# A change to a kernel

A Trainium2 kernel in raw Bass for eight cores. Each change is traced through the code before it is run; then its result is given, and at the end why.

## The inputs

From the reference program:

~~~python
D_MODEL = 1024
BATCH = 8
SEQ = 2048
DEPTH = 1
DEC_BATCH = 128
DEC_SEQ = 4
PAST_LEN = 16384
HEAD_DIM = 64
A_Q_HEADS = 8
A_KV_HEADS = 2
A_GROUP = A_Q_HEADS // A_KV_HEADS
A_WINDOW = 128
B_DIL = ((128, 1), (512, 4), (2048, 16))
B_SLOTS = 4
B_HEADS = B_SLOTS * len(B_DIL)
BLK = 128
ROPE_THETA = 10000.0
D_FF = ((8 * D_MODEL // 3 + 127) // 128) * 128
CONV_W = 3
ALPHA = (2 * DEPTH) ** 0.25
BETA = (8 * DEPTH) ** -0.25
LN_EPS = 1e-5
NEG = -1e30
SCALE = HEAD_DIM ** -0.5
A_Q = A_Q_HEADS * HEAD_DIM
A_KV = A_KV_HEADS * HEAD_DIM
B_W = B_HEADS * HEAD_DIM
N_PROJ = A_Q + 2 * A_KV + 3 * B_W + 2 * D_MODEL
SPLIT_POINTS = (A_Q, A_Q + A_KV, A_Q + 2 * A_KV, A_Q + 2 * A_KV + B_W,
                A_Q + 2 * A_KV + 2 * B_W, A_Q + 2 * A_KV + 3 * B_W,
                A_Q + 2 * A_KV + 3 * B_W + D_MODEL)
def setup_inputs(seed: int = 0) -> dict:
    key = jax.random.key(seed)
    ks = jax.random.split(key, 20)
    def nrm(k, shape, scale=1.0):
        return jax.random.normal(k, shape, jnp.float32) * scale
    la = min(A_WINDOW, PAST_LEN)
    lb1, lb2, lb3 = (min(w, PAST_LEN) for w, _ in B_DIL)
    bo = B_SLOTS * HEAD_DIM
    return {
        'x_prompt': nrm(ks[0], (BATCH, SEQ, D_MODEL)),
        'x_sample': nrm(ks[1], (DEC_BATCH, DEC_SEQ, D_MODEL)),
        'cache_a': nrm(ks[2], (DEPTH, DEC_BATCH, la, 2, A_KV_HEADS, HEAD_DIM)),
        'cache_b1': nrm(ks[3], (DEPTH, DEC_BATCH, lb1, 2, B_SLOTS, HEAD_DIM)),
        'cache_b2': nrm(ks[4], (DEPTH, DEC_BATCH, lb2, 2, B_SLOTS, HEAD_DIM)),
        'cache_b3': nrm(ks[5], (DEPTH, DEC_BATCH, lb3, 2, B_SLOTS, HEAD_DIM)),
        'state_conv': nrm(ks[6], (DEPTH, DEC_BATCH, CONV_W - 1, D_FF)),
        'w_in': nrm(ks[7], (DEPTH, D_MODEL, N_PROJ), D_MODEL ** -0.5),
        'sink_a': nrm(ks[8], (DEPTH, A_Q_HEADS), 0.5),
        'w_br_a': nrm(ks[9], (DEPTH, A_Q, D_MODEL), A_Q ** -0.5),
        'w_br_b': nrm(ks[10], (DEPTH, bo, D_MODEL), bo ** -0.5),
        'w_o': nrm(ks[11], (DEPTH, D_MODEL, D_MODEL), BETA * D_MODEL ** -0.5),
        'ln1_g': 1.0 + nrm(ks[12], (DEPTH, D_MODEL), 0.02),
        'ln1_b': nrm(ks[13], (DEPTH, D_MODEL), 0.02),
        'w_up': nrm(ks[14], (DEPTH, D_MODEL, 2 * D_FF), D_MODEL ** -0.5),
        'conv_w': nrm(ks[15], (DEPTH, CONV_W, D_FF), CONV_W ** -0.5),
        'conv_b': nrm(ks[16], (DEPTH, D_FF), 0.02),
        'w_down': nrm(ks[17], (DEPTH, D_FF, D_MODEL), BETA * D_FF ** -0.5),
        'ln2_g': 1.0 + nrm(ks[18], (DEPTH, D_MODEL), 0.02),
        'ln2_b': nrm(ks[19], (DEPTH, D_MODEL), 0.02),
    }
~~~

## The kernel

This version passes the check below. Parts that the changes do not touch are left out, as marked.

~~~python
from contextlib import ExitStack
import numpy as np
import concourse.bass as bass
import concourse.mybir as mybir
from concourse.bass_utils import run_bass_kernel_spmd
F32 = mybir.dt.float32
BF16 = mybir.dt.bfloat16
AF = mybir.ActivationFunctionType
ALU = mybir.AluOpType
AX = mybir.AxisListType
MUL, ADD = ALU.mult, ALU.add
NCORES = 8
D = 1024
SEQ = 2048
NB = SEQ // 128
NS = 16
TS = 4
NTS = NS * TS
NT = SEQ + NTS
PAST = 16384
DFF = 2816
NJ = DFF // 128
ALPHA = float(2.0 ** 0.25)
SCALE = 0.125
EPS = 1e-5
class Arena:
    def __init__(self, t, nbytes):
        self.t = t
        self.nbytes = nbytes
        self.off = 0
    def at(self, off):
        self.off = off
# ... lines 33 to 89 left out
IN_SPECS = [
# ... lines 91 to 98 left out
OUT_SPECS = [
# ... lines 100 to 106 left out
def build():
    nc = bass.Bass("TRN2", target_bir_lowering=False)
    K = Shared()
    K.nc = nc
    K.I = {n: nc.dram_tensor(n, s, F32, kind="ExternalInput").ap() for n, s in IN_SPECS}
    K.O = {n: nc.dram_tensor(n, s, F32, kind="ExternalOutput").ap() for n, s in OUT_SPECS}
    K.h_scr = nc.dram_tensor("h_scr", [NT, D], F32).ap()
    with ExitStack() as st:
        K.sem = lambda name: st.enter_context(nc.semaphore(name))
        ARENA_BYTES = 206 * 1024
        K.arena_t = st.enter_context(nc.sbuf_tensor("arena", [128, ARENA_BYTES // 2], BF16))
        K.A = Arena(K.arena_t, ARENA_BYTES)
        sb = lambda name, shape, dt: st.enter_context(nc.sbuf_tensor(name, shape, dt))
        K.ident = sb("ident_sb", [128, 128], F32)
        K.idb = sb("idb", [128, 128], BF16)
        PS = st.enter_context(nc.psum_tensor("psum", [128, 4096], F32))
        K.PS = PS
        K.bank = lambda b, n=512, o=0, p0=0, p1=128: PS[p0:p1, b * 512 + o:b * 512 + o + n]
        K.bank_bf = lambda b: PS[:, b * 512:(b + 1) * 512].bitcast(BF16)
        K.o_scr = nc.dram_tensor("o_scr", [3, SEQ, 264], F32).ap()
        K.d_os = [K.sem("d_os%d" % q) for q in range(4)]
# ... lines 128 to 132 left out
        A = K.A
# ... lines 134 to 141 left out
        K.OFF_OBT = (A.off + 63) // 64 * 64
        K.obT = A.alloc([2, NT], BF16)
        K.OFF_P2T = A.off
        K.KA = A.alloc([NS, 128], BF16)
# ... lines 146 to 188 left out
            def _(sp):
                sample[0](sp)
                mixing[0](sp)
            @block.gpsimd
            def _(pool):
                sample[1](pool)
                mixing[1](pool)
            @block.tensor
            def _(pe):
                sample[2](pe)
                mixing[2](pe)
            @block.vector
            def _(dve):
                sample[3](dve)
                mixing[3](dve)
            @block.scalar
            def _(act):
                sample[4](act)
                mixing[4](act)
    return nc
def front(K):
    nc, A, I, O, PS, bank, bank_bf, idb = K.nc, K.A, K.I, K.O, K.PS, K.bank, K.bank_bf, K.idb
    oaT = K.oaT
    NSB = 2
    A.at(0)
    xT = A.alloc([8, NT], BF16)
    WN = A.alloc([8, 1536], BF16)
    WD = [A.alloc([8, 768], BF16) for _ in range(2)]
    QKN = [A.alloc([9, 128], BF16) for _ in range(4)]
# ... lines 218 to 224 left out
    VN = A.alloc([6, 6, 65], BF16)
# ... lines 226 to 232 left out
    P = [A.alloc([1, 1024], BF16) for _ in range(2)]
    PT = [A.alloc([8, 128], BF16) for _ in range(2)]
# ... lines 235 to 237 left out
    MQ = A.alloc([1, 256], BF16)
# ... lines 239 to 245 left out
    def job(kind, i):
# ... lines 247 to 260 left out
        else:
# ... lines 262 to 275 left out
            if dst is not None:
                jb["outs"] = [(dst[:, 0:256], 0, 256), (dst[:, 256:512], 256, 256)]
                jb["out_k"] = [(0, 256, 256, 0)]
                jb["out_v"] = [(1, 0, 256, 256)]
        jobs.append(jb)
        if kind == "N":
            jb["units"] = [("A", i, 0), ("A", i, 1), ("G0", i, 0)]
# ... lines 283 to 297 left out
    NJB = len(jobs)
# ... lines 299 to 302 left out
    LAG = 3
    for j in range(NJB + LAG):
# ... lines 305 to 312 left out
        for q, u in enumerate(us):
            sl[q].update(unit=len(units), moves=True)
            units.append(u)
        for q in ps:
            sl[min(q, n - 1)]["pieces"].append((j, q))
        for q, e in enumerate(rs):
            sl[max(0, n - len(rs) + q)]["extras"].append(e)
        for q, e in enumerate(xs):
            sl[min(q, n - 1)]["extras"].append(e)
        slots.extend(sl)
    NU = len(units)
    slots += [dict(unit=None, moves=True, pieces=[], extras=[], old=[None, None, None]) for _ in range(3)]
    slots.append(dict(unit=None, moves=False, pieces=[], extras=[], old=[None, None, None]))
    line = [None, None, None]
    for q, sl in enumerate(slots):
        if sl["moves"]:
# ... lines 329 to 331 left out
            if k is not None and units[k][0] == "A" and units[k][2] == 1:
                slots[q + 1]["extras"].append(("T", units[k][1], 0))
    GB = [0, 1, 6, 7]
    use, n_use = {}, 0
    def add_use(key):
        use[key] = len(use)
    add_use(("X", 0, 0))
    for sl in slots:
# ... lines 340 to 345 left out
        for e in sl["extras"]:
            add_use(e)
    keys = list(use)
    n_p, n_r, n_v, piece_at, rope_at, v_at = 0, 0, 0, {}, {}, {}
    for j, jb in enumerate(jobs):
# ... lines 351 to 360 left out
    for j, jb in enumerate(jobs):
        rope_done.append(rope_done[-1] + sum(1 for p in jb["pieces"] if p[2]))
    ko_upto, ko_before = [], []
    for j, jb in enumerate(jobs):
        for q in range(len(jb["pieces"])):
            if (j, q) in rope_at:
                ko_upto.append((ko_upto[-1] if ko_upto else 0) + sum(1 for o in jb["out_k"] if o[0] == q))
    ko_before = [0, 0] + ko_upto[:-2]
    outs_j = [j for j, jb in enumerate(jobs) if jb["outs"]]
# ... lines 370 to 403 left out
    def t_done(e, key):
        eng, n = emptied[key]
        e.wait_ge({"VP": v_P, "VO": v_O, "S": a_T}[eng], n)
    def t_free(e, key):
        u = use[key]
        if u >= 4:
            old = keys[u - 4]
            if old[0] == "M":
                if old[1:] in rope_at:
                    e.wait_ge(v_rp, rope_at[old[1:]] + 1)
                if old[1:] in v_at:
                    e.wait_ge(a_v, v_at[old[1:]])
            else:
                t_done(e, old)
    def turned(e, key):
        e.wait_ge(p_T, n_T[key])
    def t_bank(key):
        return bank_bf(GB[use[key] % 4])
    def w_bank(key, n, o=0, p0=0, p1=128):
        return bank(GB[use[key] % 4], n, o, p0, p1)
    def x_src(pos):
        tb = xorder[pos]
        return I["xp"][tb * 128:(tb + 1) * 128, :] if tb < NB else I["xs"][:, :]
    def x_rows(pos):
        return 128 if xorder[pos] < NB else NTS
    def has_prev(k):
        kind, i, _ = units[k]
        return (kind in ("A", "G0") and i > 0) or (kind == "G1" and i >= 4)
    def u_jobs(k):
        kind, i, _ = units[k]
        name = {"A": "N", "G0": "N", "G1": "D4", "G2": "D16"}[kind]
        return [where[(name, i)]] + ([where[(name, i - (4 if kind == "G1" else 1))]] if has_prev(k) else [])
    def qk(k, c, wh):
        kind, i, cp = units[k]
        back = 0 if not wh else (4 if kind == "G1" else 1)
        T = {"A": QKN[(i - back) % 4], "G0": QKN[(i - back) % 4], "G1": QK4[(i - back) % 8], "G2": QK16[i % 4]}[kind]
        if wh is None:
            return T[:, {"A": 2 * cp, "G0": 5, "G1": 0, "G2": 0}[kind] + c, :]
        return T[:, {"A": 4, "G0": 7 + c, "G1": 2 + c, "G2": 2 + c}[kind], :]
    def val(k, c, jh, wh):
        kind, i, cp = units[k]
        if kind == "A":
            return VN[:, (i - wh) % 6, jh, :]
        if kind == "G0":
            return VN[:, (i - wh) % 6, 2 + 2 * c + jh, :]
        if kind == "G1":
            return V4[:, (i - 4 * wh) % 10, 2 * c + jh, :]
        return V16[:, i % 5, 2 * c + jh, :]
    def width(k):
        return 256 if has_prev(k) else 128
    def s_bank(k, jh):
        return 2 + 2 * (k % NSB) + jh
    def scr_rows(k):
        kind, i, _ = units[k]
        if kind == "G0":
            return K.o_scr[0][i * 128:(i + 1) * 128, :]
        if kind == "G1":
            return K.o_scr[1].rearrange("(m p r) c -> m r p c", p=128, r=4)[i // 4, i % 4]
        return K.o_scr[2].rearrange("(p r) c -> r p c", r=16)[i]
    with nc.Block() as block:
        @block.sync
        def _(sp):
            def load_rope(j):
                if j >= 4:
                    sp.wait_ge(v_rp, rope_done[j - 3])
                sp.dma_start(out=rope[j % 4][:, 0, :], in_=I["rope"][:, jobs[j]["ti"], :, :].rearrange("p a b -> p (a b)")).then_inc(d_rp[j % 4], 16)
# ... lines 470 to 492 left out
            def load_x(pos):
                if pos >= 2:
                    turned(pool, ("X", pos - 2, 0))
                pool.dma_start(out=xbf[pos % 2][0:x_rows(pos), 0, :], in_=x_src(pos)).then_inc(d_x[pos % 2], 16)
            def load_w(q):
                if q < 3:
                    pool.dma_start(out=WN[:, :, q * 512:(q + 1) * 512], in_=I["wN"].rearrange("(kc p) n -> p kc n", p=128)[:, :, q * 512:(q + 1) * 512]).then_inc(d_W[q], 16)
                else:
                    pool.dma_start(out=WD[q - 3][:, :, :], in_=I["wD"].rearrange("(kc p) n -> p kc n", p=128)[:, :, (q - 3) * 768:(q - 2) * 768]).then_inc(d_W[q], 16)
            def load_key(dst, i, sem):
                src = I["cb2"] if i < NS else I["cb3"]
                pool.dma_start(out=dst[:, :, :], in_=src[i % NS].rearrange("(m r) c -> m r c", r=(4 if i < NS else 16))[:, 0:4, 0:256]).then_inc(sem, 16)
# ... lines 505 to 568 left out
            def turn_x(pos):
                key, n = ("X", pos, 0), x_rows(pos)
                pe.wait_ge(d_x[pos % 2], 16 * (pos // 2 + 1))
                t_free(pe, key)
                for kc in range(8):
                    ins = pe.transpose(t_bank(key)[:, kc * 128:kc * 128 + n], xbf[pos % 2][0:n, 0, kc * 128:(kc + 1) * 128], idb[0:n, 0:n])
                ins.then_inc(p_T, 1)
            def turn_r(j, q):
                jb, key = jobs[j], ("R", j, q)
                n, (c0, nch) = jb["n"], jb["R"][q]
                pe.wait_ge(o_rb, rope_done[j + 1])
                t_free(pe, key)
                for h in range(nch):
                    ins = pe.transpose(t_bank(key)[:, h * 128:h * 128 + n], Rb[j % 2][0:n, 0, (c0 + h) * 128:(c0 + h + 1) * 128], idb[0:n, 0:n])
                ins.then_inc(p_T, 1)
            def turn_o(b):
                key = ("T", b, 0)
                pe.wait_ge(o_on, 2 * b + 2)
                t_free(pe, key)
                for c in range(4):
                    ins = pe.transpose(t_bank(key)[:, c * 128:(c + 1) * 128], On[b % 2][:, c, :], idb[:, :])
                ins.then_inc(p_T, 1)
            def piece(j, q):
                jb, key = jobs[j], ("M", j, q)
                n, (c0, nn, nr) = jb["n"], jb["pieces"][q]
                t_done(pe, ("X", xorder.index(jb["xn"]), 0))
                pe.wait_ge(d_W[jb["dW"][q]], 16)
                t_free(pe, key)
                for kc in range(8):
                    ins = pe.matmul(w_bank(key, nn, 0, 0, n), jb["x"](kc), jb["W"][:, kc, c0:c0 + nn], start=(kc == 0), stop=(kc == 7))
                ins.then_inc(p_m, 1)
# ... lines 600 to 617 left out
            def turn_p(k):
                key, w = ("P", k, 0), width(k)
                pe.wait_ge(a_ex, k + 1)
                t_free(pe, key)
                for s in range(4 * w // 128):
                    ins = pe.transpose(t_bank(key)[:, s * 128:(s + 1) * 128], P[k % 2][:, 0, s * 128:(s + 1) * 128], idb[:, :])
                ins.then_inc(p_T, 1)
            def values(k):
                key, nw = ("O", k, 0), width(k) // 128
                t_done(pe, ("P", k, 0))
                for j in u_jobs(k):
                    pe.wait_ge(a_v, v_at[(j, len(jobs[j]["pieces"]) - 1)])
                t_free(pe, key)
                for c in range(2):
                    for jh in range(2):
                        for wh in range(nw):
                            ins = pe.matmul(w_bank(key, 65, (2 * c + jh) * 65), PT[k % 2][:, (jh * 2 + c) * nw + wh, :], val(k, c, jh, wh),
                                            start=(wh == 0), stop=(wh == nw - 1))
                ins.then_inc(p_T, 1)
# ... lines 637 to 655 left out
        def _(dve):
            def largest(k):
                w = width(k)
                S = PS[:, s_bank(k, 0) * 512:s_bank(k, 0) * 512 + 1024].rearrange("p (j x) -> p j x", j=2)[:, :, 0:2 * w].rearrange("p j (c s) -> p j c s", c=2)
                dve.wait_ge(p_S, k + 1)
                if k >= 1:
                    dve.wait_ge(v_nm, k)
                dve.tensor_reduce(out=mx[:, 0, :].rearrange("p (j c) -> p j c", j=2), in_=S, axis=AX.X, op=ALU.max, negate=True).then_inc(v_mx, 1)
# ... lines 664 to 677 left out
            def empty_p(k):
                key, ns = ("P", k, 0), 4 * width(k) // 128
                turned(dve, key)
                dve.tensor_copy(out=PT[k % 2][:, 0:ns, :], in_=t_bank(key).rearrange("p (a b) -> p a b", b=128)[:, 0:ns, :]).then_inc(v_P, 1)
# ... lines 682 to 699 left out
            def empty_o(k):
                key = ("O", k, 0)
                turned(dve, key)
                dve.tensor_copy(out=Os[n_b[k] % 4][:, 0, 0:260], in_=w_bank(key, 260)).then_inc(v_O, 1)
            def denominator(k):
                x = n_a[k]
                t_done(dve, ("O", k, 0))
                dve.wait_ge(a_es, x + 1)
                if x >= 2:
                    dve.wait_ge(o_on, x - 1)
                dve.tensor_tensor(out=dn[x % 2][:, 0, :].rearrange("p (c j) -> p c j", c=2), in0=Ao[x % 2][:, 0, :].rearrange("p (c j d) -> p c j d", c=2, d=65)[:, :, :, 64],
                                  in1=es[x % 2][:, 0, :].rearrange("p (j c) -> p c j", j=2), op=ADD).then_inc(v_dn, 1)
            def invert(k):
                x = n_a[k]
                dve.wait_ge(v_dn, 2 * x + 1)
                dve.reciprocal(out=dn[x % 2][:, 0, :], in_=dn[x % 2][:, 0, :]).then_inc(v_dn, 1)
# ... lines 716 to 737 left out
            def empty_x(pos):
                key = ("X", pos, 0)
                turned(act, key)
                act.copy(out=xT[:, 0:8, xorder[pos] * 128:xorder[pos] * 128 + x_rows(pos)],
                         in_=t_bank(key).rearrange("p (a b) -> p a b", b=128)[:, :, 0:x_rows(pos)]).then_inc(a_T, 1)
# ... lines 743 to 758 left out
            def empty_o(k):
                x = n_a[k]
                turned(act, ("O", k, 0))
                if x >= 2:
                    act.wait_ge(o_on, x - 1)
                act.copy(out=Ao[x % 2][:, 0, :], in_=w_bank(("O", k, 0), 260)).then_inc(a_T, 1)
# ... lines 765 to 780 left out
            def empty_r(j, q):
                jb, key = jobs[j], ("R", j, q)
                c0, nch = jb["R"][q]
                turned(act, key)
                act.copy(out=jb["T"][:, c0:c0 + nch, :], in_=t_bank(key).rearrange("p (a b) -> p a b", b=128)[:, 0:nch, 0:jb["n"]]).then_inc(a_T, 1)
# ... lines 786 to 793 left out
                        copy_v(j, q)
                for kind, a, q in sl["extras"]:
                    if kind == "X":
                        empty_x(a)
                    elif kind == "R":
                        empty_r(a, q)
                    else:
                        turned(act, ("T", a, 0))
                        act.copy(out=oaT[:, 0:4, a * 128:(a + 1) * 128], in_=t_bank(("T", a, 0)).rearrange("p (a b) -> p a b", b=128)[:, 0:4, :]).then_inc(a_T, 1)
def attn_sample(K):
    nc, A, I, bank, bank_bf, PS = K.nc, K.A, K.I, K.bank, K.bank_bf, K.PS
    idb, QS, VS, oaT, obT = K.idb, K.QS, K.VS, K.oaT, K.obT
    KR, NX1 = K.KR, K.NX1
    Kx, smb, sinkr = K.Kx, K.smb, K.sinkr
    KA, K0, Kd = K.KA, K.K0, K.Kd
    A.at(K.OFF_P2T + K.KEYS_BYTES)
    Qsp = A.alloc([10, NS, 32], BF16)
    Qd = A.alloc([10, 128], BF16)
    Pb = A.alloc([2, 1344], BF16)
    Pa = A.alloc([4, 192], F32)
    Pab = A.alloc([4, 192], BF16)
    nsink = A.alloc([1, 4], F32)
    nmA = A.alloc([1, 4], F32)
    esA = A.alloc([1, 4], F32)
    deA = A.alloc([1, 4], F32)
    nmB = A.alloc([1, 2], F32)
    deB = A.alloc([1, 2], F32)
    ob = [A.alloc([2, 256], BF16) for _ in range(2)]
    gm = [A.alloc([2, 4], F32) for _ in range(2)]
    ge = [A.alloc([6, 4], F32) for _ in range(2)]
    gw = [A.alloc([6, 4], F32) for _ in range(2)]
    gd = A.alloc([2, 4], F32)
    assert A.off <= K.OFF_V
    A.at(K.OFF_XT_END)
    Om = [A.alloc([6, 264], F32) for _ in range(2)]
    Sb = A.alloc([2, 1344], F32)
    assert A.off <= 57 * 1024
    VA, V0, Vd, PTa, PTb, VR = K.VA, K.V0, K.Vd, K.PTa, K.PTb, K.VR
    MD, MC, MN = smb[:, 0, 0:512], smb[:, 0, 512:704], smb[:, 0, 704:768]
    qch = [0, 1, 2, 3, 5, 6, 9, 10, 13, 14]
    kch = [4, 4, 4, 4, 7, 8, 11, 12, 15, 16]
    uses = [("A", list(range(0, 8))), ("A", list(range(8, 16)))] + [("g0", list(range(q, q + 4))) for q in range(0, NS, 4)]
    uses += [("g1", [n]) for n in range(NS)] + [("g2", [n]) for n in range(NS)]
    U_A, U_0, U_1, U_2 = 2, 6, 22, 38
    order, emptied, use, n_e = [], [], {}, {"V": 0, "S": 0}
    for u in range(U_2):
        order.append(("K", u))
        if u >= 8 and u % 4 == 0:
            order.append(("M", (u - 8) // 4))
    for key in order:
        eng = "V" if key[0] == "M" or key[1] % 2 == 0 else "S"
        n_e[eng] += 1
        use[key] = len(emptied)
        emptied.append((eng, n_e[eng]))
    NT_ = len(order)
    s_new = lambda pc: {4: bank(4, 64, 256), 5: bank(4, 64, 320), 6: bank(4, 64, 384), 7: bank(4, 64, 448),
                        8: bank(3, 64, 384), 9: bank(3, 64, 448)}[pc]
    s_A = lambda pc, n=192, o=0: bank(2 + pc // 2, n, (pc % 2) * 192 + o)
    d_bank = {("g1", 0): 0, ("g1", 1): 1, ("g2", 0): 5, ("g2", 1): 2}
    def key_place(i):
        return Kx[i] if i < NX1 else Kd[(i - NX1) % KR]
    def spread(pc):
        base = Qsp[:, pc, 0:4, 0:8]
        return bass.AP(tensor=base.tensor, offset=base.offset, ap=[base.ap[0], [32, 4], [136, 4], [1, 8]])
    d_om = [K.sem("d_om%d" % q) for q in range(2)]
    v_gm, v_gs, a_gx, v_g, o_g, v_ob = K.sem("s_vgm"), K.sem("s_vgs"), K.sem("s_agx"), K.sem("s_vg"), K.sem("s_og"), K.sem("s_vob")
    d_m = K.d_m
    d_ka, d_k0, d_kd = K.d_ka, K.d_k0, K.d_kd
    d_va, d_vd = K.d_va, K.d_vd
    o_qz, v_qz, o_qs, a_qs, v_qs = K.sem("o_qz"), K.sem("v_qz"), K.sem("o_qs"), K.sem("a_qs"), K.sem("v_qs")
    p_kt, v_kt, a_kt, p_sc, p_new = K.sem("p_kt"), K.sem("v_kt"), K.sem("a_kt"), K.sem("p_sc"), K.sem("p_new")
    v_nA, a_eA, v_pA = K.sem("v_nA"), K.sem("a_eA"), K.sem("v_pA")
    v_sb, a_sb, v_nB, a_eB, v_rB, v_pB, a_pB = K.sem("v_sb"), K.sem("a_sb"), K.sem("v_nB"), K.sem("a_eB"), K.sem("v_rB"), K.sem("v_pB"), K.sem("a_pB")
    p_pt, v_pt, a_pt = K.sem("p_pt"), K.sem("v_pt"), K.sem("a_pt")
    K.p_pt, K.v_pt, K.a_pt, K.p_sc, K.U_2, K.v_pB, K.a_pB, K.v_ob = p_pt, v_pt, a_pt, p_sc, U_2, v_pB, a_pB, v_ob
    def sync(sp):
        for q in range(4):
            sp.wait_ge(K.d_os[q], 16 * 12)
        for m in range(NB // 2):
            if m >= 2:
                sp.wait_ge(v_ob, 2 * (m - 1))
            for i in range(2):
                b = 2 * m + i
                sp.dma_start(out=Om[m % 2][:, 3 * i:3 * i + 3, :], in_=K.o_scr.rearrange("g n x -> n g x")[b * 128:(b + 1) * 128, :, :]).then_inc(d_om[m % 2], 16)
    def gpsimd(pool):
        pool.memset(Qd[:, :, :], 0.0).then_inc(o_qz, 1)
        pool.wait_ge(o_qz, 1)
        for pc in range(10):
            pool.tensor_copy(out=Qd[0:64, pc, :].rearrange("p (g k j t) -> p g k j t", k=4, j=2, t=4)[:, :, :, 0, :],
                             in_=QS[0:64, qch[pc], :].rearrange("p (k g t) -> p g k t", g=4, t=4)).then_inc(o_qs, 1)
        for ab in range(2):
            pool.dma_start(out=K.Wg0[:, :, ab * 512:(ab + 1) * 512],
                           in_=I["wg"].rearrange("(kc p) n -> p kc n", p=128)[:, :, ab * 1024:ab * 1024 + 512]).then_inc(K.d_wg[0], 16)
        pool.dma_start(out=K.Wbra[:, :, :], in_=I["wbra"].rearrange("(kc p) n -> p kc n", p=128)).then_inc(K.d_wbr, 16)
        pool.dma_start(out=K.Wbrb[:, :, :], in_=I["wbrb"].rearrange("(kc p) n -> p kc n", p=128)).then_inc(K.d_wbr, 16)
        def load_k(i):
            pool.wait_ge(p_sc, U_0 + i - KR + 1)
            src = I["cb2"] if i < NS else I["cb3"]
            pool.dma_start(out=Kd[(i - NX1) % KR][:, :, :],
                           in_=src[i % NS].rearrange("(m r) c -> m r c", r=(4 if i < NS else 16))[:, 0:4, 0:256]).then_inc(d_kd[(i - NX1) % KR], 16)
        def merge(m):
            o = Om[m % 2]
            oh = o[:, :, 0:260].rearrange("p x (h d) -> p x h d", d=65)
            pool.wait_ge(v_g, 4 * m + 4)
            pool.tensor_tensor(out=oh[:, :, :, 0:64], in0=oh[:, :, :, 0:64], in1=gw[m % 2][:, :, :].unsqueeze(3).to_broadcast([128, 6, 4, 64]), op=MUL).then_inc(o_g, 1)
# ... lines 899 to 912 left out
    def tensor(pe):
        def k_loaded(u):
            g, ns = uses[u]
            if g == "A":
                pe.wait_ge(d_ka, 16)
            elif g == "g0":
                pe.wait_ge(d_k0, 16)
            else:
                i = ns[0] + (NS if g == "g2" else 0)
                if i < NX1:
                    pe.wait_ge(K.d_kx, 16 * NX1)
                else:
                    pe.wait_ge(d_kd[(i - NX1) % KR], 16 * ((i - NX1) // KR + 1))
        def turned(x):
            eng, n = emptied[x]
            pe.wait_ge(v_kt if eng == "V" else a_kt, n)
        def turn(u):
            g, ns = uses[u]
            x = use[("K", u)]
            k_loaded(u)
            if x >= 2:
                turned(x - 2)
            tb = bank_bf(6 + x % 2)
            for s in range(8):
                if g == "A":
                    src = KA[:, ns[s], :]
                elif g == "g0":
                    src = K0[:, ns[s // 2], (s % 2) * 128:(s % 2) * 128 + 128]
                else:
                    i = ns[0] + (NS if g == "g2" else 0)
                    src = key_place(i)[:, s // 2, (s % 2) * 128:(s % 2) * 128 + 128]
                ins = pe.transpose(tb[:, s * 128:(s + 1) * 128], src, idb[:, :])
            ins.then_inc(p_kt, 1)
        def turn_m(m):
            x = use[("M", m)]
            pe.wait_ge(v_ob, 2 * m + 2)
            turned(x - 2)
            for c in range(2):
                for i in range(2):
                    ins = pe.transpose(bank_bf(6 + x % 2)[:, (2 * c + i) * 128:(2 * c + i + 1) * 128], ob[m % 2][:, i, c * 128:(c + 1) * 128], idb[:, :])
            ins.then_inc(p_kt, 1)
        def score(u):
            g, ns = uses[u]
            turned(use[("K", u)])
            if u == 0:
                for h in range(2):
                    pe.matmul(bank(2 + h, 384), idb[:, :], MC.unsqueeze(1).to_broadcast([128, 2, 192]), start=True, stop=True)
            if u == U_A:
                pe.matmul(bank(4, 256), idb[:, :], MC[:, 0:128].unsqueeze(1).to_broadcast([128, 2, 128]), start=True, stop=True)
            if u == U_0 or u == U_1:
                if u == U_1:
                    pe.wait_ge(a_eA, 4)
                for c in range(2):
                    pe.matmul(bank(d_bank[(g, c)]), idb[:, :], MD, start=True, stop=True)
            for n in ns:
                g_, p0 = n % 4, (n % 4) * 32
                if g == "A":
                    for pc in range(4):
                        ins = pe.matmul(s_A(pc, 128)[p0:p0 + 32, :], Qsp[:, pc, n, :], KA[:, n, :],
                                        start=False, stop=True, skip_group_check=True)
                elif g == "g0":
                    for c in range(2):
                        ins = pe.matmul(bank(4, 128, c * 128, p0, p0 + 32), Qsp[:, 4 + c, n, :], K0[:, n, c * 128:(c + 1) * 128],
                                        start=False, stop=True, skip_group_check=True)
                else:
                    i, pc = (n, 6) if g == "g1" else (n + NS, 8)
                    for c in range(2):
                        ins = pe.matmul(bank(d_bank[(g, c)], 512, 0, p0, p0 + 32), Qsp[:, pc + c, n, :], key_place(i)[:, :, c * 128:(c + 1) * 128],
                                        start=False, stop=True, skip_group_check=True)
            ins.then_inc(p_sc, 1)
        turn(0)
        turn(1)
        pe.wait_ge(d_m, 32)
        pe.wait_ge(o_qs, 10)
        pe.wait_ge(a_qs, 10)
        pe.wait_ge(v_qs, 10)
        for pc in range(4, 10):
            pe.matmul(s_new(pc), idb[:, :], MC[:, 128:192] if pc < 6 else MN, start=True, stop=True)
            ins = pe.matmul(s_new(pc), Qd[:, pc, :],
                            QS[:, kch[pc], :], start=False, stop=True, skip_group_check=True)
        ins.then_inc(p_new, 1)
        score(0)
        for pc in range(4):
            ins = pe.matmul(s_A(pc, 64, 128), Qd[:, pc, :], QS[:, kch[pc], :], start=False, stop=True, skip_group_check=True)
        ins.then_inc(p_new, 1)
        for u in range(2, U_2):
            turn(u)
            score(u - 1)
            if u >= 8 and u % 4 == 0:
                turn_m((u - 8) // 4)
        score(U_2 - 1)
        pe.wait_ge(v_pA, 1)
        turned(NT_ - 2)
        for pc in range(4):
            pe.transpose(bank_bf(6)[:, pc * 256:pc * 256 + 128], Pab[:, pc, 0:128], idb[:, :])
            ins = pe.transpose(bank_bf(6)[0:64, pc * 256 + 128:pc * 256 + 256], Pab[:, pc, 128:192], idb[:, :])
        ins.then_inc(p_pt, 1)
        slots = [(c, s) for c in range(2) for s in range(12)]
        for q in range(3):
            if q == 0:
                pe.wait_ge(v_pB, 1)
                turned(NT_ - 1)
            if q == 1:
                pe.wait_ge(a_pB, 1)
                pe.wait_ge(v_pt, 1)
            if q == 2:
                pe.wait_ge(a_pt, 1)
            tb = bank_bf(7 - q % 2)
            for x, (c, s) in enumerate(slots[q * 8:(q + 1) * 8]):
                if s < 9:
                    ins = pe.transpose(tb[:, x * 128:(x + 1) * 128], Pb[:, c, s * 128:(s + 1) * 128], idb[:, :])
                else:
                    ins = pe.transpose(tb[0:64, x * 128:(x + 1) * 128], Pb[:, c, 1152 + (s - 9) * 64:1152 + (s - 8) * 64], idb[:, :])
            ins.then_inc(p_pt, 1)
    def turn_place(u):
        g, ns = uses[u]
        tb = bank_bf(6 + use[("K", u)] % 2)
        if g == "A":
            dst = KA[:, ns[0]:ns[0] + 8, :]
        elif g == "g0":
            dst = K0[:, ns[0]:ns[0] + 4, :]
        else:
            dst = key_place(ns[0] + (NS if g == "g2" else 0))[:, :, :]
        return dst, tb.rearrange("p (a b) -> p a b", b=dst.shape[2])
    def vector(dve):
        dve.wait_ge(d_m, 32)
        dve.tensor_scalar(out=nsink[:, 0, :], in0=sinkr[:, 0, :], scalar1=-1.0, scalar2=None, op0=MUL).then_inc(v_nA, 1)
        def group_weights(m):
            x = m % 2
            nm = Om[x][:, :, 260:264]
            dve.wait_ge(d_om[x], 32 * (m // 2 + 1))
            if m >= 2:
                dve.wait_ge(v_g, 4 * (m - 2) + 4)
            dve.tensor_reduce(out=gm[x][:, :, :], in_=nm.rearrange("p (b g) h -> p b h g", g=3), axis=AX.X, op=ALU.min).then_inc(v_gm, 1)
            dve.wait_ge(v_gm, m + 1)
            dve.tensor_tensor(out=ge[x][:, :, :].rearrange("p (b g) h -> p b g h", g=3), in0=gm[x][:, :, :].unsqueeze(2).to_broadcast([128, 2, 3, 4]),
                              in1=nm.rearrange("p (b g) h -> p b g h", g=3), op=ALU.subtract).then_inc(v_gs, 1)
        def group_sum(m):
            x = m % 2
            den = Om[x][:, :, 0:260].rearrange("p x (h d) -> p x h d", d=65)[:, :, :, 64]
            dve.wait_ge(a_gx, m + 1)
            if m >= 2:
                dve.wait_ge(o_g, m - 1)
            dve.tensor_tensor(out=gw[x][:, :, :], in0=ge[x][:, :, :], in1=den, op=MUL).then_inc(v_g, 1)
            dve.wait_ge(v_g, 4 * m + 1)
            dve.tensor_reduce(out=gd[:, :, :], in_=gw[x][:, :, :].rearrange("p (b g) h -> p b h g", g=3), axis=AX.X, op=ADD).then_inc(v_g, 1)
            dve.wait_ge(v_g, 4 * m + 2)
            dve.reciprocal(out=gd[:, :, :], in_=gd[:, :, :]).then_inc(v_g, 1)
            dve.wait_ge(v_g, 4 * m + 3)
            dve.tensor_tensor(out=gw[x][:, :, :].rearrange("p (b g) h -> p b g h", g=3), in0=ge[x][:, :, :].rearrange("p (b g) h -> p b g h", g=3),
                              in1=gd[:, :, :].unsqueeze(2).to_broadcast([128, 2, 3, 4]), op=MUL).then_inc(v_g, 1)
        def group_add(m):
            ob_ = Om[m % 2][:, :, 0:260].rearrange("p (b g) (h d) -> p b g h d", g=3, d=65)
            dve.wait_ge(o_g, m + 1)
            dve.tensor_tensor(out=ob_[:, :, 0, :, 0:64], in0=ob_[:, :, 0, :, 0:64], in1=ob_[:, :, 1, :, 0:64], op=ADD).then_inc(v_ob, 1)
            dve.wait_ge(v_ob, 2 * m + 1)
            if m >= 2:
                dve.wait_ge(p_kt, use[("M", m - 2)] + 1)
            dve.tensor_tensor(out=ob[m % 2][:, :, :].rearrange("p b (h d) -> p b h d", d=64), in0=ob_[:, :, 0, :, 0:64], in1=ob_[:, :, 2, :, 0:64], op=ADD).then_inc(v_ob, 1)
        dve.memset(Qsp[:, :, :, :], 0.0).then_inc(v_qz, 1)
        dve.wait_ge(v_qz, 1)
        for pc in range(10):
            dve.wait_ge(o_qs, pc + 1)
            dve.wait_ge(a_qs, pc + 1)
            dve.tensor_copy(out=spread(pc), in_=Qd[:, pc, :].rearrange("p (g k x) -> p g k x", k=4, x=8)).then_inc(v_qs, 1)
        for u in range(0, U_2, 2):
            dst, src = turn_place(u)
            dve.wait_ge(p_kt, use[("K", u)] + 1)
            dve.tensor_copy(out=dst, in_=src).then_inc(v_kt, 1)
            if u >= 8 and u % 4 == 0:
                m = (u - 8) // 4
                x = use[("M", m)]
                dve.wait_ge(p_kt, x + 1)
                dve.tensor_copy(out=obT[:, 0:2, m * 256:(m + 1) * 256], in_=bank_bf(6 + x % 2).rearrange("p (a b) -> p a b", b=256)[:, 0:2, :]).then_inc(v_kt, 1)
            if u % 4 == 0 and u // 4 < NB // 2:
                group_weights(u // 4)
            if u % 4 == 2 and (u - 2) // 4 < NB // 2:
                group_sum((u - 2) // 4)
            if u % 4 == 2 and 0 <= (u - 6) // 4 < NB // 2:
                group_add((u - 6) // 4)
            if u == U_A:
                dve.wait_ge(p_sc, U_A)
                dve.wait_ge(p_new, 2)
                for h in range(2):
                    ins = dve.tensor_reduce(out=nmA[:, 0, 2 * h:2 * h + 2], in_=bank(2 + h, 384).rearrange("p (a b) -> p a b", b=192), axis=AX.X, op=ALU.max, negate=True)
                ins.then_inc(v_nA, 1)
                dve.wait_ge(v_nA, 2)
                dve.scalar_tensor_tensor(out=nmA[:, 0, :], in0=nmA[:, 0, :], scalar=SCALE, in1=nsink[:, 0, :], op0=MUL, op1=ALU.min).then_inc(v_nA, 1)
                dve.wait_ge(v_nA, 3)
                dve.tensor_tensor(out=esA[:, 0, :], in0=sinkr[:, 0, :], in1=nmA[:, 0, :], op=ADD).then_inc(v_nA, 1)
            if u == U_0:
                dve.wait_ge(p_sc, U_0)
                dve.wait_ge(p_new, 1)
                dve.tensor_copy(out=Sb[:, :, 0:128], in_=bank(4, 256).rearrange("p (c x) -> p c x", c=2))
                dve.tensor_copy(out=Sb[:, :, 1152:1280].rearrange("p c (g x) -> p c g x", g=2), in_=bank(4, 256, 256).rearrange("p (g c x) -> p c g x", g=2, c=2)).then_inc(v_sb, 1)
                dve.wait_ge(a_eA, 5)
                dve.tensor_tensor(out=deA[:, 0, :], in0=deA[:, 0, :], in1=esA[:, 0, :], op=ADD).then_inc(v_nA, 1)
                dve.wait_ge(v_nA, 5)
                dve.reciprocal(out=deA[:, 0, :], in_=deA[:, 0, :]).then_inc(v_nA, 1)
                dve.wait_ge(v_nA, 6)
                dve.tensor_tensor(out=Pab[:, :, :], in0=Pa[:, :, :], in1=deA[:, 0, :].unsqueeze(2).to_broadcast([128, 4, 192]), op=MUL).then_inc(v_pA, 1)
            if u == U_1:
                dve.wait_ge(p_sc, U_1)
                dve.tensor_copy(out=Sb[:, 0, 128:640], in_=bank(0)).then_inc(v_sb, 1)
        dve.wait_ge(p_sc, U_2)
        dve.tensor_copy(out=Sb[:, 0, 640:1152], in_=bank(5)).then_inc(v_sb, 1)
        dve.wait_ge(a_sb, 3)
        dve.wait_ge(v_sb, 3)
        for c in range(2):
            dve.tensor_reduce(out=nmB[:, 0, c:c + 1], in_=Sb[:, c, :], axis=AX.X, op=ALU.max, negate=True).then_inc(v_nB, 1)
            dve.wait_ge(v_nB, 2 * c + 1)
            dve.tensor_scalar(out=nmB[:, 0, c:c + 1], in0=nmB[:, 0, c:c + 1], scalar1=SCALE, scalar2=None, op0=MUL).then_inc(v_nB, 1)
        for c in range(2):
            dve.wait_ge(a_eB, c + 1)
            dve.reciprocal(out=deB[:, 0, c:c + 1], in_=deB[:, 0, c:c + 1]).then_inc(v_rB, 1)
            if c == 0:
                dve.wait_ge(v_rB, 1)
                dve.tensor_scalar(out=Pb[:, 0, :], in0=Sb[:, 0, :], scalar1=deB[:, 0, 0:1], scalar2=None, op0=MUL).then_inc(v_pB, 1)
        dve.wait_ge(p_pt, 1)
        dve.tensor_copy(out=PTa[:, :, :], in_=bank_bf(6).rearrange("p (a b) -> p a b", b=128)).then_inc(v_pt, 1)
        dve.wait_ge(p_pt, 3)
        dve.tensor_copy(out=PTb[:, 8:16, :], in_=bank_bf(6).rearrange("p (a b) -> p a b", b=128)).then_inc(v_pt, 1)
    def scalar(act):
        act.wait_ge(o_qz, 1)
        for pc in range(10):
            act.copy(out=Qd[64:128, pc, :].rearrange("p (g k j t) -> p g k j t", k=4, j=2, t=4)[:, :, :, 1, :],
                     in_=QS[64:128, qch[pc], :].rearrange("p (k g t) -> p g k t", g=4, t=4)).then_inc(a_qs, 1)
        for u in range(1, U_2, 2):
            dst, src = turn_place(u)
            act.wait_ge(p_kt, use[("K", u)] + 1)
            act.copy(out=dst, in_=src).then_inc(a_kt, 1)
            if u % 4 == 1 and u // 4 < NB // 2:
                m = u // 4
                act.wait_ge(v_gs, m + 1)
                act.activation(out=ge[m % 2][:, :, :], in_=ge[m % 2][:, :, :], func=AF.Exp).then_inc(a_gx, 1)
            if u == U_A + 1:
                act.wait_ge(v_nA, 4)
                for pc in range(4):
                    act.activation(out=Pa[:, pc, :], in_=s_A(pc), func=AF.Exp, scale=SCALE, bias=nmA[:, 0, pc:pc + 1], accum_out=deA[:, 0, pc:pc + 1]).then_inc(a_eA, 1)
                act.activation(out=esA[:, 0, :], in_=esA[:, 0, :], func=AF.Exp).then_inc(a_eA, 1)
                act.wait_ge(p_new, 1)
                act.copy(out=Sb[:, :, 1280:1344], in_=bank(3, 128, 384).rearrange("p (c x) -> p c x", c=2)).then_inc(a_sb, 1)
            if u == U_1 + 1:
                act.wait_ge(p_sc, U_1)
                act.copy(out=Sb[:, 1, 128:640], in_=bank(1)).then_inc(a_sb, 1)
        act.wait_ge(p_sc, U_2)
        act.copy(out=Sb[:, 1, 640:1152], in_=bank(2)).then_inc(a_sb, 1)
        for c in range(2):
            act.wait_ge(v_nB, 2 * c + 2)
            act.activation(out=Sb[:, c, :], in_=Sb[:, c, :], func=AF.Exp, scale=SCALE, bias=nmB[:, 0, c:c + 1], accum_out=deB[:, 0, c:c + 1]).then_inc(a_eB, 1)
        act.wait_ge(v_rB, 2)
        act.activation(out=Pb[:, 1, :], in_=Sb[:, 1, :], func=AF.Copy, scale=deB[:, 0, 1:2]).then_inc(a_pB, 1)
        act.wait_ge(p_pt, 2)
        act.copy(out=PTb[:, 0:8, :], in_=bank_bf(7).rearrange("p (a b) -> p a b", b=128)).then_inc(a_pt, 1)
        act.wait_ge(p_pt, 4)
        act.copy(out=PTb[:, 16:24, :], in_=bank_bf(7).rearrange("p (a b) -> p a b", b=128)).then_inc(a_pt, 1)
    return sync, gpsimd, tensor, vector, scalar
def mix_ffn(K):
    nc, A, I, O, bank, bank_bf, idb, ident = K.nc, K.A, K.I, K.O, K.bank, K.bank_bf, K.idb, K.ident
    oaT, obT, h_scr, tiles = K.oaT, K.obT, K.h_scr, K.tiles
    A.at(0)
    xT = A.alloc([8, NT], BF16)
# ... lines 1175 to 1182 left out
    NX = 4
# ... lines 1184 to 1221 left out
    NH = 4
# ... lines 1223 to 1233 left out
    NP = SEQ - 1696
    NUT = len(upt)
    NC = NJ * NUT
    quads = [list(range(q, min(q + 4, NJ))) for q in range(0, NJ, 4)]
    NQ = len(quads)
    v4 = lambda ap: ap.rearrange("p (n t) -> p n t", t=4)
    subs = []
    for ti, (t0, TT_) in enumerate(tiles):
        for sbk in range((TT_ + 127) // 128):
            subs.append((ti, t0 + sbk * 128, min(128, TT_ - sbk * 128)))
    NSUB, NTI = len(subs), len(tiles)
    slots = []
    for ti in range(NTI + 1):
        for f in range(8):
            sl = dict(gate=(ti, f) if ti < NTI else None, out=None, norm=None, turn=None, values=None)
            olds = [q for q, sq in enumerate(subs) if sq[0] == ti - 1]
            if f // 2 < len(olds):
                sl["out"] = (olds[f // 2], f % 2)
            slots.append(sl)
    for s in range(len(slots) - 2):
        if slots[s]["out"] is not None and slots[s]["out"][1] == 1:
            slots[s + 1]["norm"] = slots[s + 2]["turn"] = slots[s]["out"][0]
    V_SLOT = 1
    for n in range(-1, NS):
        slots[V_SLOT + 1 + n]["values"] = n
    PB = [0, 2, 6, 4]
    keys, emptied, n_e = [], {}, {"S": 0, "V": 0}
    for sl in slots:
        if sl["gate"] is not None:
            keys += [sl["gate"] + (w,) for w in ("ga", "gb", "ra", "rb")]
    use = {key: u for u, key in enumerate(keys)}
    for key in keys:
        eng = "V" if key[-1] in ("ra", "rb") else "S"
# ... lines 1267 to 1269 left out
    TAIL = 8 * NTI
# ... lines 1271 to 1290 left out
    def filled(e, key):
        e.wait_ge(p_w, use[key] + 1)
    def left(e, key):
        eng, n = emptied[key]
        e.wait_ge(a_w if eng == "S" else v_w, n)
    def free(e, key):
        if use[key] >= 4:
            left(e, keys[use[key] - 4])
    def wb(key, n):
        return bank(use[key] % 4, n)
    def xrows(t0, n):
        return I["xp"][t0:t0 + n, :] if t0 < SEQ else I["xs"][t0 - SEQ:t0 - SEQ + n, :]
    def mix_done(e):
        e.wait_ge(v_h, NSUB)
        for q in range(NX):
            e.wait_ge(d_z[q], 16 * len(range(q, NSUB, NX)))
# ... lines 1307 to 1329 left out
        def load_z(i):
            _, s0, n = subs[i]
            if i >= NH:
                sp.wait_ge(v_z5, 2 * (i - NH + 1))
            sp.wait_ge(d_z[i % NX], 16 * (i // NX + 1))
            sp.dma_start(out=hb5[i % NH][0:n, 0, :], in_=h_scr[s0:s0 + n, :]).then_inc(d_hb[i % NH], 16)
# ... lines 1336 to 1364 left out
        def load_w(j):
            if j >= 3:
                pool.wait_ge(p_up, 2 * NUT * (j - 2))
            pool.dma_start(out=wu[j % 3][:, :, 0:128], in_=wupv[:, :, j * 128:(j + 1) * 128]).then_inc(d_wu[j % 3], 16)
            pool.dma_start(out=wu[j % 3][:, :, 128:256], in_=wupv[:, :, DFF + j * 128:DFF + (j + 1) * 128]).then_inc(d_wu[j % 3], 16)
        def load_v(n):
            for gi, (src, r_) in enumerate(((I["cb2"], 4), (I["cb3"], 16))):
                pool.dma_start(out=Vd[n % VR][:, gi, :, :], in_=src[n].rearrange("(m r) c -> m r c", r=r_)[:, 0:4, 256:512]).then_inc(d_vd[n % VR], 16)
        def affine(q):
            n = subs[q][2]
            rows = xs[q % NX][0:n, 0, :].rearrange("p (c x) -> p c x", c=4)
            pool.wait_ge(a_hn, 2 * q + 2)
            pool.tensor_tensor(out=rows, in0=rows, in1=ln_g[0:n, :, :], op=MUL).then_inc(o_h, 1)
            pool.wait_ge(o_h, 3 * q + 1)
            for hf in range(2):
                pool.tensor_tensor(out=rows[:, 2 * hf:2 * hf + 2, :], in0=rows[:, 2 * hf:2 * hf + 2, :], in1=ln_b[hf][0:n, :, :], op=ADD).then_inc(o_h, 1)
# ... lines 1381 to 1426 left out
    def tensor(pe):
        def gate(ti, f):
# ... lines 1429 to 1450 left out
            for c in range(2):
                ins = pe.matmul(wb(key, n), Wbrb[:, c, f * 128:(f + 1) * 128], obT[:, c, t0:t0 + n], start=(c == 0), stop=(c == 1))
            ins.then_inc(p_w, 1)
        def out(q, hf):
            ti, s0, n = subs[q]
            c0 = s0 - tiles[ti][0]
            if q == 0 and hf == 0:
                pe.wait_ge(d_wo, 16)
            pe.wait_ge(o_m, 8 * (ti + 1))
            if 2 * q + hf >= 1:
                pe.wait_ge(v_z, 2 * q + hf)
            for kc in range(8):
                ins = pe.matmul(bank(4, 512, 0, 0, n), mT[ti % 2][:, kc, c0:c0 + n], Wo[:, kc, hf * 512:(hf + 1) * 512],
                                start=(kc == 0), stop=(kc == 7))
            ins.then_inc(p_mix, 1)
        def turn_h(q):
            n = subs[q][2]
            pe.wait_ge(a_hn, 2 * q + 1)
            if q >= 1:
                pe.wait_ge(v_h, q)
            for kc in range(8):
                ins = pe.transpose(bank_bf(5)[:, kc * 128:kc * 128 + n], hb3[q % 2][0:n, 0, kc * 128:(kc + 1) * 128], idb[0:n, 0:n])
            ins.then_inc(p_h, 1)
        def values(n):
# ... lines 1475 to 1495 left out
        def turn_state():
            pe.wait_ge(d_cv, 48)
            for q, js in enumerate(quads):
                if q < 2:
                    pe.wait_ge(v_h, NSUB)
                else:
                    pe.wait_ge(a_st, q - 1)
                for j in js:
                    ins = pe.transpose(bank(4 + q % 2, 32, (j - js[0]) * 32), stc_in[0:32, 0, j * 128:(j + 1) * 128], ident[0:32, 0:32])
                ins.then_inc(p_st, 1)
# ... lines 1506 to 1529 left out
        def down(i):
            _, s0, n = subs[i]
            b0 = PB[i % 4]
            if i < 4:
                pe.wait_ge(a_a0, last_use[i] + 1)
                pe.wait_ge(v_gm, last_use[i] + 1)
            else:
                pe.wait_ge(v_z5, 2 * (i - 3))
            for hf in range(2):
                for j in range(NJ):
                    ins = pe.matmul(bank(b0 + hf, 512, 0, 0, n), gT[:, j, s0:s0 + n], Wd[:, j, hf * 512:(hf + 1) * 512], start=(j == 0), stop=(j == NJ - 1))
                ins.then_inc(p_dn, 1)
# ... lines 1542 to 1576 left out
        def sigmoid(ti, f):
            g, n = gate_no[(ti, f)], tiles[ti][1]
            for ab, w in enumerate(("ga", "gb")):
                key = (ti, f, w)
                filled(act, key)
                if g >= 2:
                    act.wait_ge(o_m, g - 1)
                act.activation(out=sg[2 * (g % 2) + ab][:, 0, 0:n], in_=wb(key, n), func=AF.Sigmoid).then_inc(a_w, 1)
        def normalise(q):
            n, zx = subs[q][2], xs[q % NX]
            act.wait_ge(v_st, 2 * q + 2)
            act.activation(out=rs[0:n, q, 0:1], in_=st3[q % 2][0:n, 0, 13:14], func=AF.Sqrt, bias=EPS).then_inc(a_sq, 1)
            act.wait_ge(v_rs, 2 * q + 2)
            if q >= 2:
                act.wait_ge(p_h, q - 1)
            act.activation(out=hb3[q % 2][0:n, 0, :], in_=zx[0:n, 0, :], func=AF.Identity, scale=rs[0:n, q, 0:1], bias=rs[0:n, q, 1:2]).then_inc(a_hn, 1)
            act.activation(out=zx[0:n, 0, :], in_=zx[0:n, 0, :], func=AF.Identity, scale=rs[0:n, q, 0:1], bias=rs[0:n, q, 1:2]).then_inc(a_hn, 1)
        def gelu(c):
            n = upt[c % NUT][1]
            act.wait_ge(v_cv, 2 * (c + 1))
            act.activation(out=a0[c % 4][:, 0, 0:n], in_=a0[c % 4][:, 0, 0:n], func=AF.Gelu).then_inc(a_ge, 1)
# ... lines 1598 to 1646 left out
    def vector(dve):
        def apply(ti, f):
            g, n = gate_no[(ti, f)], tiles[ti][1]
            for ab, (w, wg) in enumerate((("ra", "ga"), ("rb", "gb"))):
                key, t_ = (ti, f, w), sg[2 * (g % 2) + ab][:, 0, 0:n]
                filled(dve, key)
                left(dve, (ti, f, wg))
                dve.tensor_tensor(out=t_, in0=wb(key, n), in1=t_, op=MUL).then_inc(v_w, 1)
        def residual(q, hf):
            n, zx = subs[q][2], xs[q % NX]
            if hf == 0:
                dve.wait_ge(d_xs[q % NX], 16 * (q // NX + 1))
            dve.wait_ge(p_mix, 2 * q + hf + 1)
            dve.scalar_tensor_tensor(out=zx[0:n, 0, hf * 512:(hf + 1) * 512], in0=zx[0:n, 0, hf * 512:(hf + 1) * 512], scalar=ALPHA,
                                     in1=bank(4, 512, 0, 0, n), op0=MUL, op1=ADD).then_inc(v_z, 1)
        def statistics(q):
            n, st_, zx = subs[q][2], st3[q % 2], xs[q % NX]
            dve.wait_ge(v_z, 2 * q + 2)
            if q >= 2:
                dve.wait_ge(a_sq, q - 1)
                dve.wait_ge(v_rs, 2 * (q - 1))
            dve.bn_stats(out=st_[0:n, 0, 0:6], in_=zx[0:n, 0, 0:512])
            dve.bn_stats(out=st_[0:n, 0, 6:12], in_=zx[0:n, 0, 512:1024]).then_inc(v_st, 1)
            dve.wait_ge(v_st, 2 * q + 1)
            dve.bn_aggr(out=st_[0:n, 0, 12:14], in_=st_[0:n, 0, 0:12]).then_inc(v_st, 1)
        def invert(q):
            n, st_ = subs[q][2], st3[q % 2]
            dve.wait_ge(a_sq, q + 1)
            dve.reciprocal(out=rs[0:n, q, 0:1], in_=rs[0:n, q, 0:1]).then_inc(v_rs, 1)
            dve.wait_ge(v_rs, 2 * q + 1)
            dve.wait_ge(v_st, 2 * q + 2)
            dve.tensor_scalar(out=rs[0:n, q, 1:2], in0=st_[0:n, 0, 12:13], scalar1=-1.0, scalar2=rs[0:n, q, 0:1], op0=MUL, op1=MUL).then_inc(v_rs, 1)
        def place_h(q):
            _, s0, n = subs[q]
            dve.wait_ge(p_h, q + 1)
            for kc in range(8):
                ins = dve.tensor_scalar(out=hT[:, kc, s0:s0 + n], in0=bank_bf(5)[:, kc * 128:kc * 128 + n], scalar1=gcol[:, 0, kc:kc + 1],
                                        scalar2=gcol[:, 1, kc:kc + 1], op0=MUL, op1=ADD)
            ins.then_inc(v_h, 1)
        dve.wait_ge(d_gc, 16)
        for s, sl in enumerate(slots):
# ... lines 1688 to 1697 left out
            if s >= 1 and slots[s - 1]["values"] == NS - 1:
                dve.wait_ge(p_pv, NS + 1)
                for c in range(2):
                    for j in range(2):
                        ins = dve.tensor_copy(out=obT[j * 64:j * 64 + 64, c, SEQ:SEQ + NTS].rearrange("p (k g t) -> p g k t", g=4, t=4),
                                              in_=bank(7, 128, c * 128, j * 64, j * 64 + 64).rearrange("p (g k j t) -> p g k j t", k=4, j=2, t=4)[:, :, :, j, :])
                ins.then_inc(v_oe, 1)
        dve.wait_ge(d_cv, 48)
        def gate(c):
            j, (t0, TT_) = c // NUT, upt[c % NUT]
            dve.wait_ge(p_up, 2 * c + 2)
            dve.wait_ge(a_ge, c + 1)
            dve.tensor_tensor(out=gT[:, j, t0:t0 + TT_], in0=bank(PB[c % 4] + 1, TT_), in1=a0[c % 4][:, 0, 0:TT_], op=MUL).then_inc(v_gm, 1)
# ... lines 1711 to 1759 left out
_CACHE = {}
def kernel(x_prompt, x_sample, cache_a, cache_b1, cache_b2, cache_b3, state_conv,
# ... lines 1762 to 1773 left out
    for c in range(NCORES):
        n0, n1 = c * NS, (c + 1) * NS
        m = dict(shared)
        m.update(xp=xp[c], xs=xs[n0:n1].reshape(NTS, D),
                 ca=ca[n0:n1].reshape(NS, 128, 256), cb1=cb1[n0:n1].reshape(NS, 128, 512),
                 cb2=cb2[n0:n1].reshape(NS, 512, 512), cb3=cb3[n0:n1].reshape(NS, 2048, 512),
                 stc=stc[n0:n1].reshape(NS * 2, DFF))
        in_maps.append({k: np.ascontiguousarray(m[k]) for k, _ in IN_SPECS})
    if "nc" not in _CACHE:
        _CACHE["nc"] = build()
    res = run_bass_kernel_spmd(_CACHE["nc"], in_maps, core_ids=list(range(NCORES)))
    R = res.results
# ... lines 1786 to 1796 left out
~~~

## The check

Each version is built for the chip and then run in the instruction-level simulator with its race detector on. The run must end, and the outputs must be finite and agree with the reference within bounds. A version can fail by a data race, a semaphore race, a deadlock, NaN or inf, wrong values, a read of memory that it has not written, or a refusal by the build. The simulator fills memory that was never written with NaN and refuses most reads of bytes that still belong to an earlier tile.

## Change 1, to the kernel above

~~~diff
--- before.py
+++ after.py
@@ -838,8 +838,9 @@
     order, emptied, use, n_e = [], [], {}, {"V": 0, "S": 0}
     for u in range(U_2):
         order.append(("K", u))
-        if u >= 8 and u % 4 == 0:
-            order.append(("M", (u - 8) // 4))
+        if u >= 10 and u % 4 == 2:
+            order.append(("M", (u - 10) // 4))
+    order.append(("M", 7))
     for key in order:
         eng = "V" if key[0] == "M" or key[1] % 2 == 0 else "S"
         n_e[eng] += 1
@@ -998,8 +999,9 @@
         for u in range(2, U_2):
             turn(u)
             score(u - 1)
-            if u >= 8 and u % 4 == 0:
-                turn_m((u - 8) // 4)
+            if u >= 10 and u % 4 == 2:
+                turn_m((u - 10) // 4)
+        turn_m(7)
         score(U_2 - 1)
         pe.wait_ge(v_pA, 1)
         turned(NT_ - 2)
@@ -1069,6 +1071,10 @@
             if m >= 2:
                 dve.wait_ge(p_kt, use[("M", m - 2)] + 1)
             dve.tensor_tensor(out=ob[m % 2][:, :, :].rearrange("p b (h d) -> p b h d", d=64), in0=ob_[:, :, 0, :, 0:64], in1=ob_[:, :, 2, :, 0:64], op=ADD).then_inc(v_ob, 1)
+        def empty_m(m):
+            x = use[("M", m)]
+            dve.wait_ge(p_kt, x + 1)
+            dve.tensor_copy(out=obT[:, 0:2, m * 256:(m + 1) * 256], in_=bank_bf(6 + x % 2).rearrange("p (a b) -> p a b", b=256)[:, 0:2, :]).then_inc(v_kt, 1)
         dve.memset(Qsp[:, :, :, :], 0.0).then_inc(v_qz, 1)
         dve.wait_ge(v_qz, 1)
         for pc in range(10):
@@ -1079,11 +1085,8 @@
             dst, src = turn_place(u)
             dve.wait_ge(p_kt, use[("K", u)] + 1)
             dve.tensor_copy(out=dst, in_=src).then_inc(v_kt, 1)
-            if u >= 8 and u % 4 == 0:
-                m = (u - 8) // 4
-                x = use[("M", m)]
-                dve.wait_ge(p_kt, x + 1)
-                dve.tensor_copy(out=obT[:, 0:2, m * 256:(m + 1) * 256], in_=bank_bf(6 + x % 2).rearrange("p (a b) -> p a b", b=256)[:, 0:2, :]).then_inc(v_kt, 1)
+            if u >= 10 and u % 4 == 2:
+                empty_m((u - 10) // 4)
             if u % 4 == 0 and u // 4 < NB // 2:
                 group_weights(u // 4)
             if u % 4 == 2 and (u - 2) // 4 < NB // 2:
@@ -1114,6 +1117,7 @@
             if u == U_1:
                 dve.wait_ge(p_sc, U_1)
                 dve.tensor_copy(out=Sb[:, 0, 128:640], in_=bank(0)).then_inc(v_sb, 1)
+        empty_m(7)
         dve.wait_ge(p_sc, U_2)
         dve.tensor_copy(out=Sb[:, 0, 640:1152], in_=bank(5)).then_inc(v_sb, 1)
         dve.wait_ge(a_sb, 3)
~~~

### Trace

1. The hunks, in order.
 - Hunk 1: in `order`, M(m) moves from after K(4m+8) to after K(4m+10) for m = 0..6, and `("M", 7)` is appended after K37. This alters `use`, `emptied` and the bank `6 + x % 2`.
 - Hunk 2: PE calls `turn_m` after u = 10, 14, ..., 34, then `turn_m(7)` between the loop and `score(U_2 - 1)`. It touches `ob`, banks 6/7, `p_kt`, `v_ob`.
 - Hunk 3: a DVE helper `empty_m(m)`: bank 6/7 to `obT`, increments `v_kt`.
 - Hunk 4: the DVE loop calls `empty_m((u - 10) // 4)` for u = 10, 14, ....
 - Hunk 5: `empty_m(7)` after the DVE loop, before `dve.wait_ge(p_sc, U_2)`.

2. Numbering. `U_2` = 38. K0..K10 have uses 0..10, M0 = 11, K11..K14 = 12..15, M1 = 16. At the end: K34 = 40, M6 = 41, K35 = 42, K36 = 43, K37 = 44, M7 = 45. `NT_` is still 46. The test `u % 4 == 2` gives u = 10, ..., 34, so m = 0..6, and u = 38 is outside the range; M7 comes once, from the appended line. All eight m are covered in `order`, on PE and on DVE.

3. Do the engines issue in the order that the counts assume? PE runs `turn(10)`, `score(9)`, `turn_m(0)`, `turn(11)`: K10, M0, K11, as in `order`. At the end it runs `turn(37)`, `score(36)`, `turn_m(7)`: K37, M7. Hence `p_kt` reaches use + 1 with the right transpose. DVE runs K0, ..., K8, K10, M0, K12, K14, M1, ..., K34, M6, K36, M7. Its `v_kt` counts are K10 = 6, M0 = 7, K12 = 8, K36 = 26, M7 = 27, the same as `n_e["V"]`. Scalar empties odd K only, 19 in all. Each of the three semaphores has one incrementing engine, so different increments cannot meet a wait out of turn.

4. Reuse of banks 6 and 7. M0 (x = 11, bank 7) waits `turned(x - 2)` for use 9, K9, which Scalar emptied from bank 7. K11 (x = 12, bank 6) waits for K10. K12 (x = 13, bank 7) waits for use 11, M0, `v_kt` 7. Middle trip: K22 = 25, M3 = 26 in bank 6, waiting on use 24 = K21. Last: M7 = 45 in bank 7 waits on use 43 = K36, also bank 7, `v_kt` 26. The copies address the bank through `use`, in `turn_place` and `empty_m` alike, so changed parity follows on both sides. The Trainium skill's page on PSUM makes a same-bank access by two engines a hardware error; here each writer waits for the previous reader of its own bank.

5. The tail uses fixed positions: `turned(NT_ - 2)` before writing bank 6, and `turned(NT_ - 1)` before writing `bank_bf(7 - q % 2)`, bank 7 at q = 0. Formerly use 44 was M7 and 45 was K37. Do the waits still match the banks? Use 44 is now K37, even, bank 6, emptied by Scalar (`a_kt` 19); use 45 is M7, odd, bank 7, emptied by DVE (`v_kt` 27). Both match, and both counters are still waited to their final values. PE therefore observes every prompt-column write to `obT` before it leaves the sample phase and reads it in mixing.

6. Is `ob` complete when M(m) reads it? `turn_m(m)` waits `v_ob` 2m + 2. DVE's `group_add(m)` is at u = 4m + 6: m = 0 at u = 6, m = 6 at u = 30, m = 7 at u = 34. M0 is at u = 10, M6 at 34, M7 after 36, so the producing instruction stands earlier on DVE than the matching `empty_m`.

7. Is `ob` overwritten too early, now that M is later? `group_add(m)` writes `ob[m % 2]` after `dve.wait_ge(p_kt, use[("M", m - 2)] + 1)`. For m = 2 that is at u = 14, needing M0 from u = 10; for m = 7 it is u = 34, needing M5 from u = 30. At u = 14 DVE also runs `empty_m(1)` before `group_add(2)`; M1 reads `ob[1]`, filled at u = 10 by `group_add(1)`. The two-deep buffer is guarded and no wait looks ahead.

8. Deadlock in the loop. At u = 10 DVE copies K10, then stands in `empty_m(0)` until PE reaches `turn_m(0)`. PE needs K9 emptied (Scalar), `score(9)`, and `v_ob` 2 (done at u = 6). Scalar's work before K9 includes the exponential at u = 5, waiting `v_gs` 2 from DVE at u = 4. Nothing there needs DVE beyond u = 10. At u = 22, `empty_m(3)` precedes `dve.wait_ge(p_sc, U_1)`; `score(21)` precedes `turn_m(3)` on PE, so both are met in turn. At u = 34, `empty_m(6)` precedes `group_add(7)`, whereas M6 needs only `group_add(6)`.

9. The gpsimd order of `load_k` and `merge` is in omitted lines. Could `merge(m)` sit behind a key load needing a score now delayed? While DVE waits in `group_add(m)` at u = 4m + 6, the old PE could complete `score(4m+7)` before stopping at `turn_m(m)`. The new PE also completes `score(4m+7)`, even `turn(4m+9)`, stopping at `score(4m+8)` for K(4m+8). Both reach `p_sc` = 4m + 8, so no load sees less progress. `empty_m(m-1)`, now before that point, needs `score(4m+5)` and K(4m+6), the latter already copied by DVE.

10. Deadlock at the end. DVE copies K36, then `empty_m(7)` waits `p_kt` 46. PE runs `turn(37)` (waits K35), `score(36)` (K36, done), `turn_m(7)` (`v_ob` 16, issued at u = 34). Then `score(37)` waits only for Scalar's K37. DVE's later `p_sc` 38 follows. No cycle.

11. Lifetime of `ob` into the next phase. The mixing lines that reuse sample memory are omitted in part. The handed-over `p_sc` with `U_2` reaches 38 after `turn_m(7)` on PE, and the TensorE page of the Trainium skill states that MATMULs start and complete in program order. `p_pt`, `v_pB` and, through `v_rB`, `a_pB` also follow M7. `v_ob` 16 marks `ob` written, not read, in either order.

12. Operands and names. `empty_m` repeats the removed PSUM-to-SBUF copy: eight slices `m * 256` up to 2048. `use`, `bank_bf` and `obT` exist before its first call, and the removed local `m` and `x` in the DVE loop have no later reader. Its neighbours on DVE touch neither that bank nor `obT`, and in mixing what DVE writes under the name `obT` is only its sample columns.

13. Weighing. The riskiest new access is the transposing of M7 into bank 7 last, beside fixed tail waits. `turned(NT_ - 1)` now means M7 and guards exactly bank 7, while `turned(NT_ - 2)` means K37 and guards bank 6. Counts, banks and buffers agree throughout, so the forecast is a pass; the small remaining doubt is in the omitted mixing waits.

Verdict before the run: it passes the check (chance of passing: 95 in 100).

### Result

The version passed the check.

## Why change 1 passed

A near version deadlocked:

~~~text
DeadlockException: Deadlock detected!
simulate(): machine quiescent with 5 timeline(s) still parked — deadlock:
  Core 0: PE is stuck at I-9664 (EventSemaphore, just before kernel.py:1025): v_kt (Sem179) is 26 and must be >= 27. Everything found on this core that adds to it has run; DVE I-14714 (TensorCopy, kernel.py:1087) is the last in program order.
  Core 0: DVE is stuck at I-14733 (EventSemaphore, just before kernel.py:1137): p_pt (Sem193) is 1 and must be >= 3. PE I-9672 (Matmult, kernel.py:1025) would add 1, but comes 8 instructions after I-9664, where PE is stuck; 2 more instructions would add to it.
[cut]
~~~

From that version to this one:

~~~diff
--- before.py
+++ after.py
@@ -1118,4 +1118,5 @@
                 dve.wait_ge(p_sc, U_1)
                 dve.tensor_copy(out=Sb[:, 0, 128:640], in_=bank(0)).then_inc(v_sb, 1)
+        empty_m(7)
         dve.wait_ge(p_sc, U_2)
         dve.tensor_copy(out=Sb[:, 0, 640:1152], in_=bank(5)).then_inc(v_sb, 1)
~~~

The move puts M7 last, so two fixed tail waits change meaning. With `order.append(("M", 7))` after K37, use 44 is K37 (Scalar, `a_kt` 19) and use 45 is M7 (DVE, `v_kt` 27). PE's `turned(NT_ - 1)` before the q = 0 transposes into bank 7 therefore needs the copy of M7.

The DVE loop cannot supply it: `if u >= 10 and u % 4 == 2` yields m = 0 to 6, and its even u end at 36. The loop makes 19 K copies and 7 M copies, so `v_kt` stops at 26. The line after the loop, `empty_m(7)`, adds the 27th.

The near version lacks exactly that line. Its message says `v_kt` is 26 and must be 27, and that everything which adds to it has run. PE had passed `turned(NT_ - 2)` and raised `p_pt` to 1, and only use 45 asks for 27 on `v_kt`, so the wait it names is `turned(NT_ - 1)`; the eight transposes of q = 0 follow it, as the message's 8 instructions say. DVE then waits for `p_pt` 3, which only PE's later transposes can give. That copy also fills `obT` columns 1792 to 2047; reading them unfilled was not run.

The rule comes from the code: every entry of `order` needs one increment on its engine. In the passing version PE issues `turn_m(7)` before `score(U_2 - 1)`, and DVE calls `empty_m(7)` before its `p_sc` 38 wait, so neither waits on the other's later work.

On a chip. No chip run of this version is shown, and a pass in the simulator leaves that open.

The trace in hindsight. The forecast was right. Steps 3 and 5 decided it: `v_kt` ends at 27 through M7, and use 45 is the last tail wait; the near version's 26 against 27 confirms that count.

Step 12 is false in "Its neighbours on DVE touch neither that bank": K36 is use 43 and M7 use 45, both bank 7, and K36's copy is the one just before `empty_m(7)`. It is harmless: both are DVE reads, and `turn_m(7)` waits for K36 through `turned(x - 2)`.

The other recounted numbers hold. Steps 9 and 11, and the closing clause of step 12 on mixing, rested partly on left-out lines; the pass settles those doubts for the checker only.

To carry over. When a per-step drain is moved in a loop so that its last index falls past the loop, count the drains on the draining engine against the use list, and recheck each wait that names a use by position from the end.
